# A change to a kernel

A Trainium2 kernel in Tile. Each change is traced through the code before it is run; then its result is given, and at the end why.

## The inputs

From the reference program:

~~~python
D_MODEL = 1024
BATCH = 1
SEQ = 2048
DEPTH = 1
HEAD_DIM = 64
N_SLOTS = 8
GROUP_PATTERNS = ((128, 1), (512, 4), (2048, 16))
N_ATTN_GROUPS = len(GROUP_PATTERNS)
ATTN_WIDTH = N_SLOTS * HEAD_DIM
QKV_WIDTH = N_ATTN_GROUPS * ATTN_WIDTH
BLOCK = 128
SSM_WIDTH = 512
SSM_GROUP = 16
SSM_GROUPS = SSM_WIDTH // SSM_GROUP
SSM_STATE = 64
DT_MIN = 1e-3
DT_MAX = 1e-1
N_BRANCHES = 2
D_IN = 3 * QKV_WIDTH + ATTN_WIDTH + 2 * SSM_WIDTH + N_BRANCHES * D_MODEL
DEEPNORM_ALPHA = (2.0 * DEPTH) ** 0.25
DEEPNORM_BETA = (8.0 * DEPTH) ** -0.25
LN_EPS = 1e-5
kernel_name = "hybrid_dilated_attn_s5_gated_deepnorm"
_drawn_inputs = setup_inputs
def setup_inputs(seed: int = 0) -> dict:
    key = jax.random.key(seed)
    ks = jax.random.split(key, 20)
    f32 = jnp.float32
    def nrm(k, shape, scale):
        return jax.random.normal(k, shape, f32) * scale
    x = jax.random.normal(ks[0], (BATCH, SEQ, D_MODEL), f32)
    w_in = nrm(ks[1], (DEPTH, D_MODEL, D_IN), D_MODEL ** -0.5)
    w_in = w_in.at[:, :, 2 * QKV_WIDTH:3 * QKV_WIDTH].multiply(DEEPNORM_BETA)
    lam_re = -0.5 + nrm(ks[2], (DEPTH, SSM_GROUPS, SSM_STATE), 0.01)
    lam_im = (math.pi * jnp.arange(SSM_STATE, dtype=f32))[None, None, :] + nrm(ks[3], (DEPTH, SSM_GROUPS, SSM_STATE), 0.01)
    log_dt = jax.random.uniform(ks[4], (DEPTH, SSM_GROUPS), f32, math.log(DT_MIN), math.log(DT_MAX))
    b_re = nrm(ks[5], (DEPTH, SSM_GROUPS, SSM_STATE, SSM_GROUP), (2.0 * SSM_GROUP) ** -0.5)
    b_im = nrm(ks[6], (DEPTH, SSM_GROUPS, SSM_STATE, SSM_GROUP), (2.0 * SSM_GROUP) ** -0.5)
    c_re = nrm(ks[7], (DEPTH, SSM_GROUPS, SSM_GROUP, SSM_STATE), (2.0 * SSM_STATE) ** -0.5)
    c_im = nrm(ks[8], (DEPTH, SSM_GROUPS, SSM_GROUP, SSM_STATE), (2.0 * SSM_STATE) ** -0.5)
    d_skip = nrm(ks[9], (DEPTH, SSM_WIDTH), 1.0)
    w_glu = nrm(ks[10], (DEPTH, SSM_WIDTH, SSM_WIDTH), SSM_WIDTH ** -0.5)
    b_glu = nrm(ks[11], (DEPTH, SSM_WIDTH), 0.01)
    w_attn_up = nrm(ks[12], (DEPTH, ATTN_WIDTH, D_MODEL), ATTN_WIDTH ** -0.5)
    w_ssm_up = nrm(ks[13], (DEPTH, SSM_WIDTH, D_MODEL), SSM_WIDTH ** -0.5)
    w_o = nrm(ks[14], (DEPTH, D_MODEL, D_MODEL), DEEPNORM_BETA * D_MODEL ** -0.5)
    ln_g = 1.0 + nrm(ks[15], (DEPTH, D_MODEL), 0.01)
    ln_b = nrm(ks[16], (DEPTH, D_MODEL), 0.01)
    return {"x": x, "w_in": w_in, "lam_re": lam_re, "lam_im": lam_im, "log_dt": log_dt,
            "b_re": b_re, "b_im": b_im, "c_re": c_re, "c_im": c_im, "d_skip": d_skip,
            "w_glu": w_glu, "b_glu": b_glu, "w_attn_up": w_attn_up, "w_ssm_up": w_ssm_up,
            "w_o": w_o, "ln_g": ln_g, "ln_b": ln_b}
def setup_inputs(seed=0):
    import zlib
    import numpy as np
    out = dict(_drawn_inputs(seed))
    spreads = {}
    factors = {'lam_re': 64.0,
     'lam_im': 64.0,
     'log_dt': 64.0,
     'b_re': 64.0,
     'b_im': 64.0,
     'c_re': 64.0,
     'c_im': 64.0,
     'w_glu': 3.421,
     'b_glu': 200.0,
     'ln_g': 187.772,
     'ln_b': 187.404}
    for name, (base, spread) in spreads.items():
        noise = np.random.default_rng([zlib.crc32(name.encode()), seed]).standard_normal(out[name].shape)
        drawn = base * np.exp(spread * noise) if base else spread * noise
        out[name] = __import__('jax').numpy.asarray(drawn.astype(out[name].dtype))
    for name, factor in factors.items():
        out[name] = (out[name] * factor).astype(out[name].dtype)
    return out
~~~

## The kernel

This version passes the check below. Parts that the changes do not touch are left out, as marked.

~~~python
import math
from contextlib import ExitStack
import numpy as np
import concourse.bass as bass
import concourse.tile as tile
from concourse import mybir
from concourse._compat import with_exitstack
F32 = mybir.dt.float32
F32R = mybir.dt.float32r
I32 = mybir.dt.int32
AF = mybir.ActivationFunctionType
OP = mybir.AluOpType
PSUM = bass.MemoryType.PSUM
DRAM = bass.MemoryType.DRAM
SEQ, DM = 2048, 1024
HALF = 1024
NPAIR = 4
DIL = (1, 4, 16)
ALPHA = 2.0 ** 0.25
LN_EPS = 1e-5
FAR = 3.0e34
GC = 4
def f32_parts(value, bits, count):
    parts, rest = [], value
    for _ in range(count - 1):
        m, e = math.frexp(rest)
        p = math.ldexp(round(math.ldexp(m, bits)), e - bits)
        parts.append(p)
        rest -= p
    parts.append(rest)
    return parts
@with_exitstack
def layer_kernel(ctx, tc, xT, xnat, w_in, w_au, w_su, w_glu, w_o, bglu, lng, lnb,
                 lam_re, lam_im, log_dt, b_re, b_im, c_re, c_im, dskip, ident_c, tabs_c, out):
    nc = tc.nc
    V, A, P, T, S = nc.vector, nc.scalar, nc.gpsimd, nc.tensor, nc.sync
    consts = ctx.enter_context(tc.tile_pool(name="consts", bufs=1))
    xpool = ctx.enter_context(tc.tile_pool(name="xpool", bufs=1))
    dram = ctx.enter_context(tc.tile_pool(name="dram", bufs=1, space=DRAM))
    psum = ctx.enter_context(tc.tile_pool(name="psum", bufs=1, space=PSUM))
    wp = ctx.enter_context(tc.tile_pool(name="wp", bufs=1))
    ctx.enter_context(tc.manual_schedule())
    ident = consts.tile([128, 128], F32, name="ident")
    S.dma_start(ident, ident_c)
    tabs = consts.tile([128, 2, 256], F32, name="tabs")
    S.dma_start(tabs, tabs_c)
    bgl = consts.tile([128, 4], F32, name="bgl")
    S.dma_start(bgl, bglu)
    def ps_tile(tag, bufs=1):
        return psum.tile([128, 512], F32, name=tag, tag=tag, bufs=bufs)
    uD = dram.tile([512, 16, 128], F32, name="uD")
    yD = dram.tile([512, 16, 128], F32, name="yD")
    attnD = [[dram.tile([128, HALF], F32, name=f"attnD{h}{p}") for p in range(NPAIR)] for h in range(2)]
    zsD = [[dram.tile([128, HALF], F32, name=f"zsD{h}{p}") for p in range(4)] for h in range(2)]
    gsD = [dram.tile([128, HALF], F32, name=f"gsD{d}") for d in range(8)]
    maD = [[dram.tile([128, HALF], F32, name=f"maD{h}{d}") for d in range(8)] for h in range(2)]
    statD = [[dram.tile([3, 2, 2, HALF], F32, name=f"statD{h}{p}") for p in range(NPAIR)] for h in range(2)]
    coefD = [[dram.tile([3, 2, HALF], F32, name=f"coefD{h}{p}") for p in range(NPAIR)] for h in range(2)]
    ncar = (1, 4, 8)
    carD = [[dram.tile([ncar[g], 128, 4, 128], F32, name=f"carD{p}{g}") for g in range(3)]
            for p in range(NPAIR)]
    X = {}
    def load_x(h):
        for kt in range(8):
            raw = wp.tile([128, HALF], F32, name="wraw", tag="wraw", bufs=2)
            S.dma_start(raw, xT[h, kt])
            hi = xpool.tile([128, HALF], F32R, name=f"xh{kt}")
            lo = xpool.tile([128, HALF], F32R, name=f"xl{kt}")
            A.copy(hi, raw)
            V.tensor_tensor(lo, raw, hi.bitcast(F32), op=OP.subtract)
            X["h", kt], X["l", kt] = hi, lo
            yield 1.0
    class Weights:
        def __init__(self, plan):
            self.plan, self.raws, self.splits, self.i = plan, [], [], 0
        def fetch(self, upto):
            while len(self.raws) < min(upto, len(self.plan)):
                src = self.plan[len(self.raws)]
                n = src.shape[1]
                raw = wp.tile([128, HALF], F32, name="wraw", tag="wraw", bufs=2)
                S.dma_start(raw[:, :n], src)
                self.raws.append((raw, n))
        def split(self, upto):
            upto = min(upto, len(self.plan))
            self.fetch(upto)
            while len(self.splits) < upto:
                raw, n = self.raws[len(self.splits)]
                hi = wp.tile([128, HALF], F32R, name="whi", tag="whi", bufs=2)
                lo = wp.tile([128, HALF], F32R, name="wlo", tag="wlo", bufs=2)
                A.copy(hi[:, :n], raw[:, :n])
                P.tensor_tensor(lo[:, :n], raw[:, :n], hi[:, :n].bitcast(F32), op=OP.subtract)
                self.splits.append((hi, lo))
        def take(self):
            self.split(self.i + 1)
            self.i += 1
            return self.splits[self.i - 1]
        def ahead(self):
            self.split(self.i + 1)
            self.fetch(self.i + 2)
    def gemm(wts, nkt, mh, ml, evac, outer=False):
        hi, lo = wts.take()
        last = 3 * nkt - 1
        def mms(ps, t, kt):
            cols = slice(t * 512, (t + 1) * 512)
            wc = slice(kt * 128, (kt + 1) * 128)
            for n, (w, m) in enumerate(((hi, mh), (hi, ml), (lo, mh))):
                T.matmul(ps, w[:, wc], m(kt)[:, cols], start=kt == 0 and n == 0, stop=3 * kt + n == last)
        if outer:
            ps = [ps_tile("proj", 3) for _ in range(2)]
# ... lines 110 to 118 left out
        for t in range(2):
            ps = ps_tile("proj", 3)
            for kt in range(nkt):
                mms(ps, t, kt)
                if kt % 2 == 1:
                    if t == 0 and kt == 1:
                        wts.ahead()
                    if kt < nkt - 1:
                        yield 6 * 0.216
            evac(t, ps)
            yield 6 * 0.216
    def xgemm(wts, evac, outer=False):
        return gemm(wts, 8, lambda k: X["h", k], lambda k: X["l", k], evac, outer)
    def interleave(bulk, bulk_total, side, side_total):
        b = s = 0.0
        bulk_on = side_on = True
        while bulk_on or side_on:
            if side_on and (not bulk_on or s / side_total <= b / bulk_total):
                try:
                    s += next(side)
                except StopIteration:
                    side_on = False
            else:
                try:
                    b += next(bulk)
                except StopIteration:
                    bulk_on = False
    def iter_until(gen, total):
        s = 0.0
        while s < total:
            w = next(gen)
            s += w
            yield w
    def with_load(load, use):
        wts.fetch(wts.i + 1)
        next(load)
        wts.split(wts.i + 1)
        next(load, None)
        for w in use:
            next(load, None)
            yield w
    def chain(gens):
        for g in gens:
            yield from g
    def gdst(ap, g, t):
        if g == 0:
            return ap.rearrange("c (n p) -> c p n", p=16)[:, 8 * t:8 * t + 8, :]
        if g == 1:
            return ap.rearrange("c (a n j) -> c j a n", a=4, j=4)[:, 2 * t:2 * t + 2]
        return ap[:, 512 * t:512 * t + 512]
    def gsrc(ap, g):
        if g == 0:
            return ap.rearrange("c (p n) -> c p n", p=8)
        if g == 1:
            return ap.rearrange("c (j a n) -> c j a n", j=2, a=4)
        return ap
    def gview(ap, g):
        if g == 0:
            return ap.rearrange("c (n p) -> c p n", p=16)
        if g == 1:
            return ap.rearrange("c (a n j) -> c j a n", a=4, j=4)
        return ap
    def pview(ap, g):
        if g == 0:
            return ap.rearrange("c (p n) -> c p n", p=16)
        if g == 1:
            return ap.rearrange("c (j a n) -> c j a n", j=4, a=4)
        return ap
    class Job:
        pass
    def job_proj(ap, wts, h, pair, g):
        j = Job()
        j.h, j.pair, j.g = h, pair, g
        j.QA = ap.tile([128, HALF], F32R, name="QA", bufs=2)
        j.QB = ap.tile([128, HALF], F32R, name="QB", bufs=2)
        j.QL = ap.tile([128, HALF], F32R, name="QL", bufs=2)
        j.KA = ap.tile([128, HALF], F32R, name="KA", bufs=2)
        j.KB = ap.tile([128, HALF], F32R, name="KB", bufs=2)
        j.VT = ap.tile([128, HALF], F32, name="VT", bufs=1)
        def ev_q(t, ps):
            a, b = ps[0:64], ps[64:128]
            A.copy(gdst(j.QA[0:64], g, t), gsrc(a, g))
            A.copy(gdst(j.QB[64:128], g, t), gsrc(b, g))
            V.tensor_tensor(gdst(j.QL[0:64], g, t), gsrc(a, g),
                            gdst(j.QA[0:64].bitcast(F32), g, t), op=OP.subtract)
            V.tensor_tensor(gdst(j.QL[64:128], g, t), gsrc(b, g),
                            gdst(j.QB[64:128].bitcast(F32), g, t), op=OP.subtract)
            A.copy(gdst(j.QA[64:128], g, t), gsrc(a, g))
            A.copy(gdst(j.QB[0:64], g, t), gsrc(b, g))
        def ev_k(t, ps):
            a, b = ps[0:64], ps[64:128]
            A.copy(gdst(j.KA[0:64], g, t), gsrc(a, g))
            A.copy(gdst(j.KB[64:128], g, t), gsrc(b, g))
            V.tensor_tensor(gdst(j.KA[64:128], g, t), gsrc(a, g),
                            gdst(j.KA[0:64].bitcast(F32), g, t), op=OP.subtract)
            V.tensor_tensor(gdst(j.KB[0:64], g, t), gsrc(b, g),
                            gdst(j.KB[64:128].bitcast(F32), g, t), op=OP.subtract)
        def ev_v(t, ps):
            A.copy(gdst(j.VT, g, t), gsrc(ps, g))
        yield from xgemm(wts, ev_q)
        yield from xgemm(wts, ev_k)
        yield from xgemm(wts, ev_v)
        jobs.append(j)
    jobs = []
    og = {}
    zsil = {}
    def fin(ap, h, pair):
        cst = ap.tile([128, 6, 16], F32, name="cst")
        S.dma_start(cst, bass.AP(tensor=statD[h][pair].tensor, offset=statD[h][pair].offset,
                                 ap=[[16, 128], [2 * HALF, 6], [1, 16]]))
        yield
        yield
        nm = cst.rearrange("q (g s) c -> q g s c", g=3)
        M = ap.tile([128, 16], F32, name="cM")
        e = ap.tile([128, 3, 16], F32, name="ce")
        d = ap.tile([128, 3, 16], F32, name="cd")
        V.tensor_tensor(M, nm[:, 0, 0], nm[:, 1, 0], op=OP.min)
        V.tensor_tensor(M, M, nm[:, 2, 0], op=OP.min)
        V.tensor_tensor(e, M[:, None, :].to_broadcast([128, 3, 16]), nm[:, :, 0, :], op=OP.subtract)
        A.activation(e, e, AF.Exp)
        V.tensor_tensor(d, e, nm[:, :, 1, :], op=OP.mult)
        V.tensor_tensor(M, d[:, 0], d[:, 1], op=OP.add)
        V.tensor_tensor(M, M, d[:, 2], op=OP.add)
        V.reciprocal(M, M)
        V.tensor_tensor(e, e, M[:, None, :].to_broadcast([128, 3, 16]), op=OP.mult)
        S.dma_start(bass.AP(tensor=coefD[h][pair].tensor, offset=coefD[h][pair].offset,
                            ap=[[16, 128], [2 * HALF, 3], [1, 16]]), e)
        yield
        yield
        o = [og[pair, g] for g in range(3)]
        for g in range(3):
            cB = ap.tile([128, HALF], F32, name="cB")
            for s in range(2):
                S.dma_start(cB[64 * s:64 * s + 64],
                            bass.AP(tensor=coefD[h][pair].tensor,
                                    offset=coefD[h][pair].offset + (2 * g + s) * HALF,
                                    ap=[[0, 64], [1, HALF]]))
            yield
            yield
            V.tensor_tensor(gview(o[g], g), gview(o[g], g), pview(cB, g), op=OP.mult)
            yield
        for g in (0, 1):
            V.tensor_tensor(pview(o[2], g), pview(o[2], g), gview(o[g], g), op=OP.add)
            yield
        V.scalar_tensor_tensor(o[2], o[2], 0.5, zsil[pair], op0=OP.mult, op1=OP.mult)
        S.dma_start(attnD[h][pair], o[2])
        yield
    fins = []
    def step_fin():
        if fins:
            try:
                next(fins[0])
            except StopIteration:
                fins.pop(0)
    def job_attn(ap, j):
        h, pair, g = j.h, j.pair, j.g
        r = DIL[g]
        bias = ap.tile([128, 2, 256], F32, name="bias", bufs=2)
        for s in range(2):
            slope = 2.0 ** (-(2 * pair + s + 1))
            V.tensor_scalar(bias[:, s], tabs[:, 1 if g == 2 else 0], -8.0 * slope * r, None, op0=OP.mult)
        VA = ap.tile([128, 8, 128], F32R, name="VA", bufs=2)
        VB = ap.tile([128, 8, 128], F32R, name="VB", bufs=2)
        def v_side(q):
            vt = ps_tile("tr")
            for i in range(4):
                T.transpose(vt[:, i * 128:(i + 1) * 128], j.VT[:, (4 * q + i) * 128:(4 * q + i + 1) * 128], ident)
            v4 = vt.rearrange("k (i c) -> k i c", i=4)
            sl = slice(4 * q, 4 * q + 4)
            A.copy(VA[:, sl, 0:64], v4[:, :, 0:64])
            A.copy(VB[:, sl, 64:128], v4[:, :, 64:128])
            V.tensor_tensor(VA[:, sl, 64:128], v4[:, :, 0:64], VA[:, sl, 0:64].bitcast(F32), op=OP.subtract)
            V.tensor_tensor(VB[:, sl, 0:64], v4[:, :, 64:128], VB[:, sl, 64:128].bitcast(F32), op=OP.subtract)
        def save_car():
            keep = {0: slice(7, 8), 1: slice(1, 8, 2), 2: slice(0, 8)}[g]
            cd = carD[pair][g].rearrange("t k f c -> k t f c")
            S.dma_start(cd[:, :, 0], j.KA.bitcast(F32).rearrange("k (t c) -> k t c", c=128)[:, keep])
            S.dma_start(cd[:, :, 1], j.KB.bitcast(F32).rearrange("k (t c) -> k t c", c=128)[:, keep])
            S.dma_start(cd[:, :, 2], VA[:, keep].bitcast(F32))
            S.dma_start(cd[:, :, 3], VB[:, keep].bitcast(F32))
        prev = {}
        car_idx = {}
        for i in range(8):
            if g == 0:
                prev[i] = "tile" if i else ("car" if h else None)
                car_idx[i] = 0
            elif g == 1:
                prev[i] = "tile" if i % 2 else ("car" if h else None)
                car_idx[i] = i // 2
            else:
                prev[i] = "car" if h else None
                car_idx[i] = i
        car = {}
        def load_car(i, what):
            if 0 <= i < 8 and prev[i] == "car":
                n = "kv".index(what)
                car[what, i] = ap.tile([128, 2, 128], F32R, name="car" + what, bufs=2)
                S.dma_start(car[what, i].bitcast(F32), carD[pair][g][car_idx[i]][:, 2 * n:2 * n + 2])
        st = ap.tile([128, 2, 2, 8], F32, name="st", bufs=2)
        PT = {}
        for s in range(2):
            for w in "hl":
                PT[s, w] = ap.tile([128, 4, 128], F32R, name=f"PT{s}{w}")
        Sx, O = {}, {}
        KK = (j.KA, j.KB)
        QQ = (j.QA, j.QB)
        VV = (VA, VB)
        og[pair, g] = ap.tile([128, HALF], F32, name="og", bufs=4)
        def scol(i):
            return (i if g != 1 else (i % 2) * 4 + i // 2)
        def scores(i):
            ps2 = [ps_tile("sca"), ps_tile("scb")]
            qc = slice(i * 128, (i + 1) * 128)
            for s in range(2):
                rows = slice(64 * s, 64 * s + 64)
                def mm(c0, n, k):
                    T.matmul(ps2[s][:, c0:c0 + n], QQ[s][:, qc], k, start=True, stop=False)
                    T.matmul(ps2[s][:, c0:c0 + n], j.QL[rows, qc], k[rows], start=False, stop=True)
                if prev[i] == "tile":
                    mm(0, 256, KK[s][:, (i - 1) * 128:(i + 1) * 128])
                else:
                    if prev[i] == "car":
                        mm(0, 128, car["k", i][:, s])
                    mm(128, 128, KK[s][:, qc])
            lo = 0 if prev[i] else 128
            sx = ap.tile([128, 2, 256], F32, name="Sx", bufs=2)
            Sx[i] = sx
# ... lines 346 to 353 left out
        def transposes(i):
            ps = ps_tile("tr")
            p3 = ps.rearrange("k (s b c) -> k s b c", s=2, b=2)
            even = i % 2 == 0
            for s in range(2):
                for b in range(2):
                    if b == 0 and not prev[i]:
                        continue
                    d = b if not even else 1 - b
                    T.transpose(p3[:, s, d, :], Sx[i][:, s, b * 128:(b + 1) * 128], ident)
            for s in range(2):
                for w in "hl":
                    if prev[i]:
                        src = p3[:, s]
                        dst = PT[s, w][:, 0::3] if even else PT[s, w][:, 1:3]
                        hid = PT[s, "h"][:, 0::3] if even else PT[s, "h"][:, 1:3]
                    else:
                        pos = 0 if even else 2
                        src = p3[:, s, 0 if even else 1]
                        dst = PT[s, w][:, pos]
                        hid = PT[s, "h"][:, pos]
                    if w == "h":
                        A.copy(dst, src)
                    else:
                        V.tensor_tensor(dst, src, hid.bitcast(F32), op=OP.subtract)
        def pv(i):
            if i % 4 == 0:
                O[0], O[1] = ps_tile("oa"), ps_tile("ob")
            units = []
            pc, pp = ((0, 3) if i % 2 == 0 else (2, 1))
            if prev[i] == "car":
                units.append((None, i, pp, 1))
            elif prev[i] == "tile":
                if i % 4 == 0:
                    units.append((i - 1, i, pp, 1))
                else:
                    units.append((i - 1, i - 1, pp - 1, 2))
            nxt = i < 7 and prev[i + 1] == "tile" and i % 4 != 3
            if not nxt:
                units.append((i, i, pc, 1))
            for s in range(2):
                for kt, q, pos, n in units:
                    o = O[s][:, (q % 4) * 128:(q % 4 + n) * 128]
                    w = car["v", i][:, s] if kt is None else VV[s][:, kt]
                    for x in "hl":
                        first = O.get(("n", s, i // 4), True)
                        T.matmul(o, w, PT[s, x][:, pos:pos + n], start=first, stop=False, skip_group_check=True)
                        O["n", s, i // 4] = False
            if i % 4 == 3:
                ot = ap.tile([128, 512], F32, name="ot")
                cols = slice((i - 3) * 128, (i + 1) * 128)
                dst = og[pair, g]
                A.copy(ot[0:64], O[0][64:128])
                A.copy(ot[64:128], O[1][0:64])
                V.tensor_tensor(dst[0:64, cols], O[0][0:64], ot[0:64], op=OP.add)
                V.tensor_tensor(dst[64:128, cols], O[1][64:128], ot[64:128], op=OP.add)
        load_car(0, "k")
        v_side(0)
        yield 0.5
        for step in range(10):
            if step < 8:
                scores(step)
                load_car(step + 1, "k")
            yield 0.45
            if step == 0:
                v_side(1)
                if h == 0:
                    save_car()
            if step >= 2:
                pv(step - 2)
            if 1 <= step <= 8:
                transposes(step - 1)
            load_car(step - 1, "v")
            step_fin()
            yield 1.0
        ps = ps_tile("tr")
        T.transpose(ps[0:32, 0:128], st.rearrange("q a s i -> q (a s i)"), ident)
        sr = ap.tile([32, 128], F32, name="sr")
        dst = statD[h][pair][g]
        if g == 0:
            V.tensor_copy(sr.rearrange("r (p n) -> r p n", p=16),
                          ps[0:32, 0:128].rearrange("r (n p) -> r p n", p=16))
            for a in range(2):
                for s in range(2):
                    S.dma_start(dst[a, s].rearrange("(p b n) -> b p n", p=16, n=8),
                                sr[a * 16 + s * 8:a * 16 + s * 8 + 8].rearrange("b (p n) -> b p n", p=16))
        elif g == 1:
            V.tensor_copy(sr.rearrange("r (j n) -> r j n", j=4),
                          ps[0:32, 0:128].rearrange("r (n j) -> r j n", j=4))
            for a in range(2):
                for s in range(2):
                    for b in range(2):
                        r0 = a * 16 + s * 8 + b * 4
                        S.dma_start(dst[a, s].rearrange("(j f b n) -> b f j n", j=4, f=4, b=2)[b],
                                    sr[r0:r0 + 4].rearrange("f (j n) -> f j n", j=4))
        else:
            V.tensor_copy(sr, ps[0:32, 0:128])
            S.dma_start(dst.rearrange("a s (t q) -> (a s t) q", q=128), sr)
        if g == 2:
            fins.append(fin(ap, h, pair))
        yield 0.2
    def u_block(h, b, outer=False):
        def ev(t, ps):
            ut = wp.tile([128, 512], F32, name="th", tag="th", bufs=2)
            A.copy(ut, ps)
            S.dma_start(uD[b * 128:(b + 1) * 128, 8 * t:8 * t + 8, 64 * h:64 * h + 64],
                        ut.rearrange("c (p n) -> c p n", p=8))
        return xgemm(wts, ev, outer)
    def za_block(ap, pair):
        def ev(t, ps):
            if t == 0:
                zsil[pair] = ap.tile([128, HALF], F32, name="zs", bufs=1)
            zt = wp.tile([128, 512], F32, name="th", tag="th", bufs=2)
            A.activation(zt, ps, AF.Tanh, scale=0.5)
            V.scalar_tensor_tensor(zsil[pair][:, t * 512:(t + 1) * 512], zt, 1.0, ps, op0=OP.add, op1=OP.mult)
        return xgemm(wts, ev)
    def zs_block(h, b, outer=False):
        def ev(t, ps):
            zt = wp.tile([128, 512], F32, name="th", tag="th", bufs=2)
            A.activation(zt, ps, AF.Tanh, scale=0.5)
            V.scalar_tensor_tensor(zt, zt, 1.0, ps, op0=OP.add, op1=OP.mult)
            S.dma_start(zsD[h][b][:, t * 512:(t + 1) * 512], zt)
        return xgemm(wts, ev, outer)
    def gate_block(d):
        def ev(t, ps):
            zt = wp.tile([128, 512], F32, name="th", tag="th", bufs=2)
            A.activation(zt, ps, AF.Tanh, scale=0.5)
            S.dma_start(gsD[d][:, t * 512:(t + 1) * 512], zt)
        return xgemm(wts, ev)
    KEPT = 2
    plan = []
    for h in range(2):
        plan += [w_in[40 + b] for b in range(4)]
        for pair in range(NPAIR):
            for g in range(3):
                plan += [w_in[12 * m + g * 4 + pair] for m in range(3)]
                if g == 2:
                    plan.append(w_in[36 + pair])
        plan += [w_in[44 + b] for b in range(4)]
    for h in (1, 0):
# ... lines 494 to 498 left out
        for d in range(8):
            if h == 0 or d < KEPT:
                plan.append(w_in[56 + d])
            plan.append(w_su[d])
        for grp in range(2):
            for q in range(4):
                plan += [w_o[q, 0], w_o[q, 1]]
    wts = Weights(plan)
    def drain(g):
        for _ in g:
            pass
    BLK = 48 * 0.216
    with tc.tile_pool(name="ap", bufs=1) as ap:
        pend = None
        for h in range(2):
            bulk = [with_load(load_x(h), u_block(h, 0, outer=True))] + [u_block(h, b) for b in range(1, 4)]
            n = 4
            for pair in range(NPAIR):
                for g in range(3):
                    bulk.append(job_proj(ap, wts, h, pair, g))
                    n += 3
                    if g == 2:
                        bulk.append(za_block(ap, pair))
                        n += 1
                    if pend is None:
                        drain(chain(bulk))
                    else:
                        interleave(chain(bulk), n * BLK, pend, 16.0)
                    pend = job_attn(ap, jobs.pop())
                    bulk, n = [], 0
            if h == 0:
                part = iter_until(pend, 5.0)
                interleave(chain([zs_block(0, b, outer=b == 3) for b in range(4)]), 4 * BLK, part, 5.0)
        def tail():
            yield from pend
            while fins:
                step_fin()
                yield 1.0
        interleave(chain([zs_block(1, b) for b in range(4)]), 4 * BLK, tail(), 26.0)
    gp = ctx.enter_context(tc.tile_pool(name="gp", bufs=1))
    def load_act(src, i):
        raw = gp.tile([128, HALF], F32, name="ld", tag="ld", bufs=2)
        S.dma_start(raw, src)
        hi = gp.tile([128, HALF], F32R, name=f"ah{i}", tag=f"a{2 * i}")
        lo = gp.tile([128, HALF], F32R, name=f"al{i}", tag=f"a{2 * i + 1}")
        A.copy(hi, raw)
        V.tensor_tensor(lo, raw, hi.bitcast(F32), op=OP.subtract)
        return hi, lo
    def stage_a(h):
        act = []
        for d in range(8):
            th = {}
            def ev_g(t, ps):
                th[t] = wp.tile([128, 512], F32, name="th", tag="th", bufs=2)
                A.activation(th[t], ps, AF.Tanh, scale=0.5)
            def ev_y(t, ps):
                V.scalar_tensor_tensor(th[t], th[t], 1.0, ps, op0=OP.add, op1=OP.mult)
                S.dma_start(maD[h][d][:, t * 512:(t + 1) * 512], th[t])
            yield from xgemm(wts, ev_g)
            if d == 0:
                for p in range(NPAIR):
                    act.append(load_act(attnD[h][p], p))
            yield from gemm(wts, 4, lambda k: act[k][0], lambda k: act[k][1], ev_y)
    def s5(sp):
        G = 32
        prm = {}
        for nm, src in (("lr", lam_re), ("li", lam_im), ("ld", log_dt), ("dk", dskip)):
            prm[nm] = sp.tile([128, G], F32, name="p_" + nm)
            S.dma_start(prm[nm], src)
        cnt = [0]
        def small(n=1):
            cnt[0] += 1
            return sp.tile([128, n * G], F32, name=f"sm{cnt[0]}")
        tmp = {}
        def tm(k):
            if k not in tmp:
                tmp[k] = small()
            return tmp[k]
        def mul(o, a, b):
            V.tensor_tensor(o, a, b, op=OP.mult)
        def add(o, a, b):
            V.tensor_tensor(o, a, b, op=OP.add)
        def sub(o, a, b):
            V.tensor_tensor(o, a, b, op=OP.subtract)
        def ts(o, a, s1, op0, s2=None, op1=None):
            if s2 is None:
                V.tensor_scalar(o, a, s1, None, op0=op0)
            else:
                V.tensor_scalar(o, a, s1, s2, op0=op0, op1=op1)
        def rnd(o, a):
            ts(o, a, 12582912.0, OP.add)
            ts(o, o, 12582912.0, OP.subtract)
        def poly(o, r, cs):
            ts(o, r, cs[0], OP.mult, cs[1], OP.add)
            for c in cs[2:]:
                mul(o, o, r)
                ts(o, o, c, OP.add)
        ib = sp.tile([128, G], I32, name="ib")
        def pow2(o, k):
            ts(o, k, 127.0, OP.add, 8388608.0, OP.mult)
            V.tensor_copy(ib, o)
            V.tensor_copy(o, ib.bitcast(F32))
# ... lines 601 to 673 left out
        pr = sp.tile([128, G, 9], F32, name="pwr")
        pi = sp.tile([128, G, 9], F32, name="pwi")
# ... lines 676 to 679 left out
        tp = sp.tile([128, G, 4], F32, name="tpw")
        def cmul(dr, di, a_r, a_i, b_r, b_i, tt):
            mul(dr, a_r, b_r)
            mul(tt, a_i, b_i)
            sub(dr, dr, tt)
            mul(di, a_r, b_i)
            mul(tt, a_i, b_r)
            add(di, di, tt)
# ... lines 688 to 692 left out
        Q1 = sp.tile([128, G, 8], F32, name="Q1")
        Q2 = sp.tile([128, G, 8], F32, name="Q2")
        w3 = sp.tile([128, 3, G, 8], F32, name="w3", tag="E2")
# ... lines 696 to 704 left out
        P1 = sp.tile([128, G, 9], F32, name="P1")
        P2 = sp.tile([128, G, 9], F32, name="P2")
# ... lines 707 to 710 left out
        ks = sp.tile([128, 16, 8, 3], F32, name="ks")
        for par in range(2):
            rows = slice(64 * par, 64 * par + 64)
            ev = lambda ap_: ap_[rows].rearrange("s (a b) k -> s a b k", b=2)[:, :, par, 8]
            V.tensor_copy(ks[rows, :, 0, 0], ev(pr))
            V.tensor_copy(ks[rows, :, 0, 1], ev(pi))
        tk = sp.tile([128, 16], F32, name="tk")
# ... lines 718 to 722 left out
        K0D = dram.tile([16, G, 240], F32, name="K0D")
        zt = sp.tile([16, 112], F32, name="zt0")
# ... lines 725 to 727 left out
        for nm in ("r0", "i0", "r1", "i1"):
            zb[nm] = sp.tile([128, 192], F32, name="zb" + nm)
            V.memset(zb[nm][:, 0:64], 0.0)
        def setup(c):
            g0 = c * GC
            gs = slice(g0, g0 + GC)
            E = sp.tile([128, GC, 8, 16], F32, name="E")
            E2 = sp.tile([128, GC, 9, 16], F32, name="E2", tag="E2")
            F = sp.tile([128, GC, 9, 16], F32, name="F", bufs=2)
            for nm, src in (("br", b_re), ("bi", b_im), ("cr", c_re), ("ci", c_im)):
                prm[nm] = sp.tile([128, GC, 16], F32, name="p_" + nm, bufs=2)
                S.dma_start(prm[nm], src[:, gs])
            yield 0
            bj = lambda ap_, n: ap_[:, gs, :, None].to_broadcast([128, GC, n, 16])
# ... lines 742 to 750 left out
            MI = sp.tile([128, GC, 128], F32, name="MI", bufs=2)
            MD = sp.tile([128, GC, 128], F32, name="MD", bufs=2)
            for q in range(GC // 4):
                ps = ps_tile("sca")
                for i in range(4):
                    gg = 4 * q + i
                    T.matmul(ps[0:16, i * 128:(i + 1) * 128], E[:, gg, 7, :],
                             F[:, gg, 0:8, :].rearrange("s k c -> s (k c)"), start=True, stop=True)
                k0 = sp.tile([16, 4, 128], F32, name="k0")
                A.copy(k0, ps[0:16].rearrange("c (g m) -> c g m", g=4))
                S.dma_start(K0D[:, g0 + 4 * q:g0 + 4 * q + 4, 112:240], k0)
                yield 1.0
                pt = ps_tile("tr")
                for i in range(4):
                    gg = 4 * q + i
                    T.transpose(pt[:, i * 128:(i + 1) * 128], E[:, gg].rearrange("s j c -> s (j c)"), ident)
                A.copy(MI[:, 4 * q:4 * q + 4], pt.rearrange("c (g m) -> c g m", g=4))
                yield 0.5
            for i in range(8):
# ... lines 770 to 777 left out
        def load_u(pg):
            if pg >= 16:
                return
            uT[pg] = sp.tile([128, 2, 2, 128], F32, name="uT", bufs=4)
            for i in range(2):
                ch = (2 * pg + i) * 16
                for hh in range(2):
                    S.dma_start(uT[pg][:, i, hh],
                                uD[ch:ch + 16, 8 * hh:8 * hh + 8].rearrange("c j n -> j c n"))
        mats = {}
        def setup_all():
            for c in range(G // GC):
                while c >= front[0] + 2:
                    yield None
                mats[c] = yield from setup(c)
        front = [0]
        st_gen = setup_all()
        def ensure(c):
            while c < G // GC and c not in mats:
                w = next(st_gen, None)
                yield w or 0.0
        def feed():
            w = next(st_gen, None)
            return w or 0.0
        BRI, XSt = {}, {}
        def part_a(pg):
            F, MI, MD = mats[2 * pg // GC]
            U = uT[pg]
            ps = ps_tile("sca")
            for i in range(2):
                T.matmul(ps[:, i * 256:(i + 1) * 256], MI[:, (2 * pg + i) % GC],
                         U[:, i].rearrange("s h n -> s (h n)"), start=True, stop=True)
            BR = sp.tile([128, 2, 128], F32, name="BR", bufs=2)
            BI = sp.tile([128, 2, 128], F32, name="BI", bufs=2)
            for i in range(2):
                rows = slice(64 * i, 64 * i + 64)
                src = ps[:, i * 256:(i + 1) * 256].rearrange("s (h n) -> s h n", h=2)
                A.copy(BR[rows], src[0:64])
                A.copy(BI[rows], src[64:128])
            BRI[pg] = (BR, BI)
        def part_b(pg):
            BR, BI = BRI[pg]
            sc = lambda n, w: ks[:, pg, n, w:w + 1]
            D = slice(64, 192)
            def stt(o, a, s, b):
                V.scalar_tensor_tensor(o, a, s, b, op0=OP.mult, op1=OP.add)
# ... lines 824 to 830 left out
            for n in range(7):
                d = 1 << n
                r, i_ = zb[f"r{cur}"], zb[f"i{cur}"]
                r2_, i2_ = zb[f"r{1 - cur}"], zb[f"i{1 - cur}"]
                Dd = slice(64 - d, 192 - d)
                stt(r2_[:, D], r[:, Dd], sc(n + 1, 0), r[:, D])
                stt(i2_[:, D], i_[:, Dd], sc(n + 1, 0), i_[:, D])
# ... lines 838 to 841 left out
            r, i_ = zb[f"r{cur}"], zb[f"i{cur}"]
            D1 = slice(63, 191)
            XS = sp.tile([128, 2, 2, 128], F32, name="XS", bufs=2)
            for i in range(2):
                rows = slice(64 * i, 64 * i + 64)
                A.copy(XS[0:64, i, 0], r[rows, D1])
                A.copy(XS[64:128, i, 0], i_[rows, D1])
            stt(BR[:, 0], r[:, D1], sc(0, 0), BR[:, 0])
            stt(BI[:, 0], i_[:, D1], sc(0, 0), BI[:, 0])
            for i in range(2):
                rows = slice(64 * i, 64 * i + 64)
                scr = lambda w: ks[rows, pg, 0, w:w + 1]
                V.scalar_tensor_tensor(XS[0:64, i, 1], i_[rows, D1], scr(2), BR[rows, 0], op0=OP.mult, op1=OP.add)
# ... lines 855 to 857 left out
        def part_c(pg):
            F, MI, MD = mats[2 * pg // GC]
            U, XS = uT[pg], XSt[pg]
            Y = sp.tile([128, 2, 2, 128], F32, name="Y", bufs=1)
            py = ps_tile("scb")
            for i in range(2):
                gg = (2 * pg + i) % GC
                o = py[:, i * 256:(i + 1) * 256]
                T.matmul(o, MD[:, gg], U[:, i].rearrange("s h n -> s (h n)"), start=True, stop=False)
                T.matmul(o, F[:, gg, 1:9, :].rearrange("s k c -> s (k c)"),
                         XS[:, i].rearrange("s h n -> s (h n)"), start=False, stop=True)
# ... lines 869 to 874 left out
        NP_ = G // 2
# ... lines 876 to 898 left out
    Y_ = {}
    def yprep(h, mp):
        for b in range(4):
            y = gp.tile([128, HALF], F32, name="ld", tag="ld", bufs=2)
            S.dma_start(y, yD[b * 128:(b + 1) * 128, :, 64 * h:64 * h + 64])
            yield 0.5
            t = mp.tile([128, HALF], F32, name="yt", tag="m15")
# ... lines 906 to 911 left out
            yf = mp.tile([128, HALF], F32, name=f"yf{b}", tag=f"m{8 + b}")
            V.scalar_tensor_tensor(yf, t, 1.0, y, op0=OP.add, op1=OP.mult)
            hi = mp.tile([128, HALF], F32R, name=f"yh{b}", tag=f"m{b}")
            lo = mp.tile([128, HALF], F32R, name=f"yl{b}", tag=f"m{4 + b}")
# ... lines 916 to 920 left out
    def stage_glu(h, sact):
        for e in range(4):
            box = {}
            def ev(t, ps):
                if t == 0:
                    box["zs"] = gp.tile([128, HALF], F32, name="ld", tag="ld", bufs=2)
                    S.dma_start(box["zs"], zsD[h][e])
                    box["hi"] = gp.tile([128, HALF], F32R, name=f"sh{e}", tag=f"a{2 * e}")
                    box["lo"] = gp.tile([128, HALF], F32R, name=f"sl{e}", tag=f"a{2 * e + 1}")
                cols = slice(t * 512, (t + 1) * 512)
                th = wp.tile([128, 512], F32, name="th", tag="th", bufs=2)
                A.activation(th, ps, AF.Tanh, scale=0.5, bias=bgl_h[:, e:e + 1])
                V.scalar_tensor_tensor(th, th, 1.0, Y_[e][2][:, cols], op0=OP.add, op1=OP.mult)
                V.tensor_tensor(th, th, box["zs"][:, cols], op=OP.mult)
                A.activation(box["hi"][:, cols], th, AF.Copy, scale=0.125)
                V.scalar_tensor_tensor(box["lo"][:, cols], th, 0.125, box["hi"][:, cols].bitcast(F32),
                                       op0=OP.mult, op1=OP.subtract)
                if t == 1:
                    sact.append((box["hi"], box["lo"]))
            yield from gemm(wts, 4, lambda k: Y_[k][0], lambda k: Y_[k][1], ev)
    bgl_h = consts.tile([128, 4], F32, name="bgl_h")
    V.tensor_scalar(bgl_h, bgl, 0.5, None, op0=OP.mult)
    def stage_b(h, mp, sact, mact):
        for d in range(8):
            box = {}
            hi = mp.tile([128, HALF], F32R, name=f"mh{d}", tag=f"m{d}")
            lo = mp.tile([128, HALF], F32R, name=f"ml{d}", tag=f"m{8 + d}")
            kept = h == 0 or d < KEPT
            def ma():
                box["ma"] = gp.tile([128, HALF], F32, name="ld", tag="ld", bufs=2)
                S.dma_start(box["ma"], maD[h][d])
            def ev_g(t, ps):
                box[t] = wp.tile([128, 512], F32, name="th", tag="th", bufs=2)
                A.activation(box[t], ps, AF.Tanh, scale=0.5)
                if t == 0:
                    ma()
            def ev_y(t, ps):
                cols = slice(t * 512, (t + 1) * 512)
                th = box[t]
                V.scalar_tensor_tensor(th, th, 1.0, ps, op0=OP.add, op1=OP.mult)
                V.tensor_tensor(th, th, box["ma"][:, cols], op=OP.add)
                A.activation(hi[:, cols], th, AF.Copy, scale=0.5)
                V.scalar_tensor_tensor(lo[:, cols], th, 0.5, hi[:, cols].bitcast(F32),
                                       op0=OP.mult, op1=OP.subtract)
            if kept:
                yield from xgemm(wts, ev_g)
            else:
                for t in range(2):
                    box[t] = wp.tile([128, 512], F32, name="th", tag="th", bufs=2)
# ... lines 970 to 973 left out
    def token_rows(ap_, h, tt):
        return ap_.rearrange("(n p) d -> p n d", p=16)[2 * tt:2 * tt + 2, 64 * h:64 * h + 64]
    def stage_c(h, mact):
        banks = ("proj", "proj", "proj", "scb")
        for grp in range(2):
            tts = range(4 * grp, 4 * grp + 4)
            H = {tt: gp.tile([128, DM], F32, name=f"h{tt}", tag=f"a{tt}") for tt in tts}
# ... lines 981 to 1007 left out
    def layer_norm(h, tt, x):
        bs = wp.tile([128, 2, 6], F32, name="bs", tag="bs", bufs=2)
        mv = wp.tile([128, 2], F32, name="mv", tag="mv", bufs=2)
# ... lines 1011 to 1013 left out
        v = wp.tile([128, 4], F32, name="rv", tag="rv", bufs=2)
        ri = wp.tile([128, 1], I32, name="ri", tag="ri", bufs=2)
# ... lines 1016 to 1033 left out
    LN = {}
    def gates_ahead():
        for d in range(KEPT, 8):
            yield from gate_block(d)
    box = {}
    def s5_side():
        with tc.tile_pool(name="sp", bufs=1) as sp:
            yield from s5(sp)
        box["mp"] = ctx.enter_context(tc.tile_pool(name="mp", bufs=1))
        yield from yprep(1, box["mp"])
    interleave(chain([stage_a(1), gates_ahead()]), 14.5 * BLK, s5_side(), 300.0)
    mp = box["mp"]
    for nm, src, tags in (("g", lng, ("sca", "tr")), ("b", lnb, ("oa", "ob"))):
        LN[nm] = []
        for q in range(2):
            stg = wp.tile([128, 512], F32, name="th", tag="th", bufs=2)
# ... lines 1050 to 1063 left out
_OUTS = [((SEQ, DM), 'float32')]
def host_layout(inp):
# ... lines 1066 to 1071 left out
    def blocks(w, nf):
        kk, ff = w.shape
        return c(w.reshape(kk // 128, 128, ff // nf, nf).transpose(2, 1, 0, 3).reshape(ff // nf, 128, -1))
# ... lines 1075 to 1092 left out
    d["dskip"] = c(np.tile(a["d_skip"][0].reshape(32, 16).T, (8, 1)))
# ... lines 1094 to 1103 left out
def kernel(**inputs):
# ... lines 1105 to 1108 left out
    for name, a in host_layout(inputs).items():
        arrays[f"in_{name}_dram"] = a
        args[name] = nc.dram_tensor(f"in_{name}_dram", a.shape, mybir.dt.from_np(a.dtype), kind="ExternalInput").ap()
    args["out"] = nc.dram_tensor("out_0_dram", (SEQ, DM), F32, kind="ExternalOutput").ap()
# ... lines 1113 to 1117 left out
~~~

## The check

Each version is built for the chip and then run in the instruction-level simulator with its race detector on. The run must end, and the outputs must be finite and agree with the reference within bounds. A version can fail by a data race, a semaphore race, a deadlock, NaN or inf, wrong values, a read of memory that it has not written, or a refusal by the build. The simulator fills memory that was never written with NaN and refuses most reads of bytes that still belong to an earlier tile. Tile gives a tile its slot at its first write; tiles of one tag take their slots in the order in which the code first writes them, while other ready work may be reordered; a deadlock over slots is found when the kernel is built. The race detector takes semaphore waits and drains, with what follows from them, as order. Queue order serves between TensorE's matmuls and transposes, except in the row-tile case below; on another engine it does not order a compute instruction's write after an earlier compute instruction's read, whatever the distance. It also counts as data races, when nothing orders them, two engines on one PSUM bank and 32-partition quadrant, reads included; two matmuls from different row tiles of one tiling mode into one bank and quadrant; and two Pool instructions in which different Q7 cores both read or both write the same 16 partitions, the cores being counted from each operand's start partition. A wait on an engine's compute instruction covers its earlier compute instructions. Most reads of SBUF or PSUM bytes last written under another tensor's name are refused, padding included.

## Change 1, to the kernel above

~~~diff
--- before.py
+++ after.py
@@ -199,12 +199,12 @@
             a, b = ps[0:64], ps[64:128]
             A.copy(gdst(j.QA[0:64], g, t), gsrc(a, g))
             A.copy(gdst(j.QB[64:128], g, t), gsrc(b, g))
+            A.copy(gdst(j.QA[64:128], g, t), gsrc(a, g))
+            A.copy(gdst(j.QB[0:64], g, t), gsrc(b, g))
             V.tensor_tensor(gdst(j.QL[0:64], g, t), gsrc(a, g),
                             gdst(j.QA[0:64].bitcast(F32), g, t), op=OP.subtract)
             V.tensor_tensor(gdst(j.QL[64:128], g, t), gsrc(b, g),
                             gdst(j.QB[64:128].bitcast(F32), g, t), op=OP.subtract)
-            A.copy(gdst(j.QA[64:128], g, t), gsrc(a, g))
-            A.copy(gdst(j.QB[0:64], g, t), gsrc(b, g))
         def ev_k(t, ps):
             a, b = ps[0:64], ps[64:128]
             A.copy(gdst(j.KA[0:64], g, t), gsrc(a, g))
@@ -223,10 +223,11 @@
     og = {}
     zsil = {}
     def fin(ap, h, pair):
+        yield
+        yield
         cst = ap.tile([128, 6, 16], F32, name="cst")
         S.dma_start(cst, bass.AP(tensor=statD[h][pair].tensor, offset=statD[h][pair].offset,
                                  ap=[[16, 128], [2 * HALF, 6], [1, 16]]))
-        yield
         yield
         nm = cst.rearrange("q (g s) c -> q g s c", g=3)
         M = ap.tile([128, 16], F32, name="cM")
@@ -246,17 +247,23 @@
         yield
         yield
         o = [og[pair, g] for g in range(3)]
-        for g in range(3):
-            cB = ap.tile([128, HALF], F32, name="cB")
+        cB = {}
+        def load_coef(g):
+            cB[g] = ap.tile([128, HALF], F32, name="cB")
             for s in range(2):
-                S.dma_start(cB[64 * s:64 * s + 64],
+                S.dma_start(cB[g][64 * s:64 * s + 64],
                             bass.AP(tensor=coefD[h][pair].tensor,
                                     offset=coefD[h][pair].offset + (2 * g + s) * HALF,
                                     ap=[[0, 64], [1, HALF]]))
+        load_coef(0)
+        yield
+        for g in range(3):
+            V.tensor_tensor(gview(o[g], g), gview(o[g], g), pview(cB[g], g), op=OP.mult)
             yield
-            yield
-            V.tensor_tensor(gview(o[g], g), gview(o[g], g), pview(cB, g), op=OP.mult)
-            yield
+            if g < 2:
+                load_coef(g + 1)
+            if g == 1:
+                yield
         for g in (0, 1):
             V.tensor_tensor(pview(o[2], g), pview(o[2], g), gview(o[g], g), op=OP.add)
             yield
@@ -264,12 +271,11 @@
         S.dma_start(attnD[h][pair], o[2])
         yield
     fins = []
+    self_done = object()
     def step_fin():
-        if fins:
-            try:
-                next(fins[0])
-            except StopIteration:
-                fins.pop(0)
+        for f in list(fins):
+            if next(f, self_done) is self_done:
+                fins.remove(f)
     def job_attn(ap, j):
         h, pair, g = j.h, j.pair, j.g
         r = DIL[g]
@@ -316,9 +322,8 @@
                 S.dma_start(car[what, i].bitcast(F32), carD[pair][g][car_idx[i]][:, 2 * n:2 * n + 2])
         st = ap.tile([128, 2, 2, 8], F32, name="st", bufs=2)
         PT = {}
-        for s in range(2):
-            for w in "hl":
-                PT[s, w] = ap.tile([128, 4, 128], F32R, name=f"PT{s}{w}")
+        for w in "hl":
+            PT[w] = ap.tile([128, 2, 4, 128], F32R, name="PT" + w)
         Sx, O = {}, {}
         KK = (j.KA, j.KB)
         QQ = (j.QA, j.QB)
@@ -361,21 +366,14 @@
                         continue
                     d = b if not even else 1 - b
                     T.transpose(p3[:, s, d, :], Sx[i][:, s, b * 128:(b + 1) * 128], ident)
-            for s in range(2):
-                for w in "hl":
-                    if prev[i]:
-                        src = p3[:, s]
-                        dst = PT[s, w][:, 0::3] if even else PT[s, w][:, 1:3]
-                        hid = PT[s, "h"][:, 0::3] if even else PT[s, "h"][:, 1:3]
-                    else:
-                        pos = 0 if even else 2
-                        src = p3[:, s, 0 if even else 1]
-                        dst = PT[s, w][:, pos]
-                        hid = PT[s, "h"][:, pos]
-                    if w == "h":
-                        A.copy(dst, src)
-                    else:
-                        V.tensor_tensor(dst, src, hid.bitcast(F32), op=OP.subtract)
+            if prev[i]:
+                src = p3
+                sel = slice(0, 4, 3) if even else slice(1, 3)
+            else:
+                src = p3[:, :, 0 if even else 1]
+                sel = 0 if even else 2
+            A.copy(PT["h"][:, :, sel], src)
+            V.tensor_tensor(PT["l"][:, :, sel], src, PT["h"][:, :, sel].bitcast(F32), op=OP.subtract)
         def pv(i):
             if i % 4 == 0:
                 O[0], O[1] = ps_tile("oa"), ps_tile("ob")
@@ -397,7 +395,7 @@
                     w = car["v", i][:, s] if kt is None else VV[s][:, kt]
                     for x in "hl":
                         first = O.get(("n", s, i // 4), True)
-                        T.matmul(o, w, PT[s, x][:, pos:pos + n], start=first, stop=False, skip_group_check=True)
+                        T.matmul(o, w, PT[x][:, s, pos:pos + n], start=first, stop=False, skip_group_check=True)
                         O["n", s, i // 4] = False
             if i % 4 == 3:
                 ot = ap.tile([128, 512], F32, name="ot")
@@ -417,8 +415,8 @@
             yield 0.45
             if step == 0:
                 v_side(1)
-                if h == 0:
-                    save_car()
+            if step == 1 and h == 0:
+                save_car()
             if step >= 2:
                 pv(step - 2)
             if 1 <= step <= 8:
@@ -429,29 +427,32 @@
         ps = ps_tile("tr")
         T.transpose(ps[0:32, 0:128], st.rearrange("q a s i -> q (a s i)"), ident)
         sr = ap.tile([32, 128], F32, name="sr")
-        dst = statD[h][pair][g]
         if g == 0:
             V.tensor_copy(sr.rearrange("r (p n) -> r p n", p=16),
                           ps[0:32, 0:128].rearrange("r (n p) -> r p n", p=16))
-            for a in range(2):
-                for s in range(2):
-                    S.dma_start(dst[a, s].rearrange("(p b n) -> b p n", p=16, n=8),
-                                sr[a * 16 + s * 8:a * 16 + s * 8 + 8].rearrange("b (p n) -> b p n", p=16))
         elif g == 1:
             V.tensor_copy(sr.rearrange("r (j n) -> r j n", j=4),
                           ps[0:32, 0:128].rearrange("r (n j) -> r j n", j=4))
-            for a in range(2):
-                for s in range(2):
+        else:
+            V.tensor_copy(sr, ps[0:32, 0:128])
+        fins.append(save_stats(statD[h][pair][g], sr, g))
+        if g == 2:
+            fins.append(fin(ap, h, pair))
+        yield 0.2
+    def save_stats(dst, sr, g):
+        yield
+        for a in range(2):
+            for s in range(2):
+                if g == 0:
+                    S.dma_start(dst[a, s].rearrange("(p b n) -> b p n", p=16, n=8),
+                                sr[a * 16 + s * 8:a * 16 + s * 8 + 8].rearrange("b (p n) -> b p n", p=16))
+                elif g == 1:
                     for b in range(2):
                         r0 = a * 16 + s * 8 + b * 4
                         S.dma_start(dst[a, s].rearrange("(j f b n) -> b f j n", j=4, f=4, b=2)[b],
                                     sr[r0:r0 + 4].rearrange("f (j n) -> f j n", j=4))
-        else:
-            V.tensor_copy(sr, ps[0:32, 0:128])
+        if g == 2:
             S.dma_start(dst.rearrange("a s (t q) -> (a s t) q", q=128), sr)
-        if g == 2:
-            fins.append(fin(ap, h, pair))
-        yield 0.2
     def u_block(h, b, outer=False):
         def ev(t, ps):
             ut = wp.tile([128, 512], F32, name="th", tag="th", bufs=2)
~~~

### Trace

1. The hunks in order.
 - `ev_q`: the copies into `j.QA[64:128]` and `j.QB[0:64]` now precede the two `QL` subtractions. Buffers: one `proj` bank, QA, QB, QL.
 - `fin` head: two bare yields come before the `cst` load, and one yield follows it.
 - `fin` middle: `load_coef(g)` fills `cB[g]` (tag `cB`, one slot), with fewer yields.
 - `step_fin`: steps every generator in `fins`.
 - PT: four `[128,4,128]` tiles become `PTh` and `PTl`, each `[128,2,4,128]`.
 - `transposes`: one A copy and one V subtract cover both s.
 - `pv`: reads `PT[x][:, s, pos:pos + n]`.
 - `save_car`: moves from step 0 to step 1.
 - `save_stats`: a generator issues the statD DMAs later, reading `sr`.

2. `ev_q`. Does a V subtraction read something not yet written or since overwritten? It reads `j.QA[0:64]` and `j.QB[64:128]`, written by the first two A copies. The moved copies write QA rows 64-127 and QB rows 0-63, which are disjoint from those reads. All six instructions read one PSUM bank on two engines. The Trainium skill's PSUM page says that reads against reads collide too, so A and V must be ordered. Tile serializes any same-bank pair of two engines within a tensor, so V now waits for the fourth A copy, which also covers the first two. The next matmul into that `proj` slot waits for the tile's last V read. The values are the same.

3. Order of statD writes and the `cst` read. At the end of a g=2 job, `fins` gets `save_stats`, then `fin`. Call 1 puts `save_stats` at its yield and `fin` at its first. Call 2 issues `S.dma_start(dst.rearrange("a s (t q) -> (a s t) q", q=128), sr)` and removes `save_stats`, while `fin` reaches its second yield. Call 3 issues the `cst` load. Could g=0 or g=1 rows still be missing? Their `save_stats` enters at the end of its own job and finishes at call 2 of the following job, which makes ten calls. All twelve (g, a, s) rows are traced as written before the read, and the DRAM tile dependency makes the load wait for their completion. `list(fins)` is a copy, so removal inside the loop skips nothing.

4. `save_stats` branches. For g=0 there are 4 DMAs with r0 = a*16+s*8. For g=1 there are 8 DMAs, with `b` looped inside. For g=2 the loops issue nothing and the single DMA stands outside them. The patterns match the removed ones. Could the one-slot `sr` be rewritten too soon? Its next first write is at the end of the next job, after ten `step_fin` calls, while the last read is traced at call 2. That write waits for those DMAs, which depend on nothing later. For the very last job `tail()` loops `while fins`, so both generators run out inside the `ap` pool.

5. `fin` by call number:
 - 3: load `cst`.
 - 4: compute e and store coefD.
 - 5: nothing.
 - 6: `load_coef(0)`.
 - 7: multiply g=0.
 - 8: `load_coef(1)`, multiply g=1.
 - 9: `load_coef(2)`.
 - 10: multiply g=2.
 - 11 and 12: the adds.
 - 13: the product with `zsil` and the attnD store.
 - 14: ends.

 Does the single `cB` slot get two live tiles? Load 1 is traced after multiply 0, and load 2 after multiply 1, so each new first write waits only on an earlier reader. The multiply at call 8 directly follows its load, which only makes V wait for the DMA.

6. `og` has four slots. After pair p's g=2 job, three belong to `fin`. The next job's `og` takes the fourth at its step 5, where `pv(3)` first writes. The job after that needs the slot of `og[p,0]` at its own step 5, before that step's `step_fin`. By then `fin` has had 10 + 5 = 15 calls. The last read of `og[p,0]` is at call 11 and `fin` ends at 14. The following pair member needs `og[p,1]` later still. No write under `manual_schedule` comes ahead of the read that it must wait for.

7. `zs` has one slot, and call 13 reads `zsil[p]`. The next first write is in `za_block(p+1)`, interleaved with the job for (p+1, g=1). It stands after three projection blocks of four, at about 3.5/4 of the bulk, so the side is near 14 of 16. Call 13 falls in that job's step 2, about 5 units in. At the half boundary the pair-3 `fin` is appended after the rest of the g=2 job and then stepped by two h=1 jobs in the same way. The slot is free in time.

8. Could two `fin` generators overlap on `cst`, `cM`, `ce` or `cd`? One pair supplies 30 calls and `fin` uses 14. They do not meet.

9. PT shapes. With `prev[i]` set, `src = p3` is [128,2,2,128]. For even i, `slice(0, 4, 3)` selects positions 0 and 3, giving [128,2,2,128] with free steps 512, 384, 1. For odd i, positions 1 and 2 are selected. That is three free dims as written. With no previous block, the integer index gives [128,2,128] on both sides.

10. PT contents. Even i: b=1 goes to d=0, hence position 0; b=0 goes to d=1, hence position 3; `pv` uses (0, 3). Odd i: d=b, positions 1 and 2; `pv` uses (2, 1). For i=0 with no predecessor, d=0 and position 0 are used, and the source index is 0. An odd i without one has d=1, index 1 and position 2. Unwritten halves of the `tr` bank are skipped in that case. `PT["l"]` is computed after `PT["h"]`, so A and V are ordered on the bank as well.

11. Could PT be overwritten while `pv` still needs it? In step n, `pv(n-2)` precedes `transposes(n-1)`. `pv(1)` at step 3 reads positions 0 and 1, then `transposes(2)` rewrites 0 and 3. `pv(2)` at step 4 reads 2:4, then `transposes(3)` rewrites 1 and 2. At the last trip, step 9 runs only `pv(7)`. The merged tiles may add waits, all on earlier instructions. Bytes: 2 × 4096 equals 4 × 2048 per partition.

12. `save_car` at step 1: `v_side(0)` and `v_side(1)` have filled all eight VA and VB blocks, and KA and KB are complete. These have two slots each, and a later tile's write waits for the DMA reads. The carD readers run only at h=1, far later.

13. `scores` is partly left out, but its order against `st` and `Sx` is untouched. Forecast: a pass is expected. The riskiest new access is the delayed statD write ahead of the `cst` read, closed by the two leading yields in `fin` and by `save_stats` standing ahead of `fin` in `fins`.

Verdict before the run: it passes the check (chance of passing: 91 in 100).

### Result

The version passed the check.

## Why change 1 passed

A near version deadlocked:

~~~text
DeadlockException: Deadlock detected!
Tile og_2420 (needed by I-2710, InstTensorTensor from kernel.py::400) is waiting for a slot of tag 'og' (without tag= or offset=, a tile's tag is its name) of pool 'ap' (bufs=4); all of that tag's slots are held by og_1081, og_1561, og_1974, og_658.
Tile tr_2750 (needed by I-2751, InstMatmult from kernel.py::362) is waiting for a slot of tag 'tr' (without tag= or offset=, a tile's tag is its name) of pool 'psum' (bufs=1); all of that tag's slots are held by tr_2712.
If the tiles on a line above must be live at the same time, raise bufs= for their tag or give some of them another tag.
  line 1108, in kernel: with tile.TileContext(nc) as tc:
~~~

From that version to this one:

~~~diff
--- before.py
+++ after.py
@@ -224,8 +224,9 @@
     zsil = {}
     def fin(ap, h, pair):
+        yield
+        yield
         cst = ap.tile([128, 6, 16], F32, name="cst")
         S.dma_start(cst, bass.AP(tensor=statD[h][pair].tensor, offset=statD[h][pair].offset,
                                  ap=[[16, 128], [2 * HALF, 6], [1, 16]]))
-        yield
         yield
         nm = cst.rearrange("q (g s) c -> q g s c", g=3)
@@ -247,15 +248,21 @@
         yield
         o = [og[pair, g] for g in range(3)]
-        for g in range(3):
-            cB = ap.tile([128, HALF], F32, name="cB")
+        cB = {}
+        def load_coef(g):
+            cB[g] = ap.tile([128, HALF], F32, name="cB")
             for s in range(2):
-                S.dma_start(cB[64 * s:64 * s + 64],
+                S.dma_start(cB[g][64 * s:64 * s + 64],
                             bass.AP(tensor=coefD[h][pair].tensor,
                                     offset=coefD[h][pair].offset + (2 * g + s) * HALF,
                                     ap=[[0, 64], [1, HALF]]))
+        load_coef(0)
+        yield
+        for g in range(3):
+            V.tensor_tensor(gview(o[g], g), gview(o[g], g), pview(cB[g], g), op=OP.mult)
             yield
-            yield
-            V.tensor_tensor(gview(o[g], g), gview(o[g], g), pview(cB, g), op=OP.mult)
-            yield
+            if g < 2:
+                load_coef(g + 1)
+            if g == 1:
+                yield
         for g in (0, 1):
             V.tensor_tensor(pview(o[2], g), pview(o[2], g), gview(o[g], g), op=OP.add)
@@ -265,10 +272,9 @@
         yield
     fins = []
+    self_done = object()
     def step_fin():
-        if fins:
-            try:
-                next(fins[0])
-            except StopIteration:
-                fins.pop(0)
+        for f in list(fins):
+            if next(f, self_done) is self_done:
+                fins.remove(f)
     def job_attn(ap, j):
         h, pair, g = j.h, j.pair, j.g
~~~

The tight place is the four-slot `og` tag. The job two after a pair's g=2 job first writes its `og` in `pv(3)`, at its step 5 and ahead of that step's `step_fin()`. Only 10 + 5 = 15 calls precede it. That tile takes the slot of `og[p,0]`, whose last read is `fin`'s first add.

In this version `step_fin` advances every entry (`for f in list(fins):`), so `save_stats` costs `fin` no call, and the add falls at call 11.

The near version stepped only `next(fins[0])`. `save_stats` used calls 1 and 2, and `fin`, with its three yields per g, reached the add on its own call 14, call 16 overall. The write stood ahead of the read that would free its slot. The message agrees: `og_2420`, needed by an `InstTensorTensor`, waits while four `og` tiles hold all slots. The `tr` line is likely a consequence. The rule, that a slot returns only after its holder's last access while scheduled order is kept, comes from the message and the code's `manual_schedule()`.

The shorter `fin` alone, behind a serial queue, would add at call 13 (not run). Stepping in parallel makes the leading yields matter: without them the `cst` load would be issued at call 1, before the g=2 statD store at call 2.

On a chip. No chip run of this version is shown, and a pass in the simulator leaves that open.

The trace in hindsight. Step 6 decided it: call 11 against 15 calls available, recounted and correct. Step 5's schedule, from `cst` at call 3 to the end at call 14, also recounts, as do step 3's twelve rows, step 8's 30 calls and step 11's bytes.

One false phrase: step 11, "step 9 runs only `pv(7)`"; `step_fin()` runs there too, as step 6's ten calls per job require.

Step 13 named the statD order as riskiest; the near run shows the `og` slots were the tight place, which step 6 had closed. Step 13 also leaned on the partly left-out `scores`. The pass settles, for the simulator, the merged PT selections and the delayed `save_car`.

To carry over. When deferred work that frees slots is queued behind other generators, count the steps to its last read of each tile and compare them with the steps before that slot's next first write in program order.
